# A change to a kernel

A Trainium2 kernel in Tile. Each change is traced through the code before it is run; then its result is given, and at the end why.

## The inputs

From the reference program:

~~~python
D_MODEL = 2048
BATCH = 1
SEQ = 512
DEPTH = 1
RW_HEADS = 16
RW_HEAD = 64
RW_DIM = RW_HEADS * RW_HEAD
DECAY_LORA = 96
ICLR_LORA = 96
GATE_LORA = 256
GN_EPS = 64e-5
ATT_HEADS = 16
ATT_KV_HEADS = 4
ATT_GROUP = ATT_HEADS // ATT_KV_HEADS
ATT_HEAD = 64
ATT_Q_DIM = ATT_HEADS * ATT_HEAD
ATT_KV_DIM = ATT_KV_HEADS * ATT_HEAD
WINDOW = 128
BLOCK = 128
D_FF = 5632
CONV_W = 3
RMS_EPS = 1e-6
NEG_BIG = -1e30
RW_SHIFT_COLS = 3 * RW_DIM + DECAY_LORA + ICLR_LORA + GATE_LORA
ATT_COLS = ATT_Q_DIM + 2 * ATT_KV_DIM
GATE_COLS = 2 * D_MODEL
IN_COLS = RW_SHIFT_COLS + ATT_COLS + GATE_COLS
kernel_name = "hybrid_rwkv7_swa_gated_convffn"
_drawn_inputs = setup_inputs
def setup_inputs(seed: int = 0) -> dict:
    key = jax.random.key(seed)
    ks = jax.random.split(key, 26)
    f32 = jnp.float32
    L = DEPTH
    nrm = lambda k, shape, s: jax.random.normal(k, shape, f32) * s
    return {
        "x": nrm(ks[0], (BATCH, SEQ, D_MODEL), 1.0),
        "norm1_g": 1.0 + nrm(ks[1], (L, D_MODEL), 0.02),
        "w_in": nrm(ks[2], (L, D_MODEL, IN_COLS), D_MODEL ** -0.5),
        "rw_mu": jax.random.uniform(ks[3], (L, RW_SHIFT_COLS), f32),
        "rw_w0": jax.random.uniform(ks[4], (L, RW_DIM), f32, -6.0, -1.0),
        "rw_w2": nrm(ks[5], (L, DECAY_LORA, RW_DIM), 0.1 * DECAY_LORA ** -0.5),
        "rw_a0": nrm(ks[6], (L, RW_DIM), 0.5),
        "rw_a2": nrm(ks[7], (L, ICLR_LORA, RW_DIM), ICLR_LORA ** -0.5),
        "rw_g2": nrm(ks[8], (L, GATE_LORA, RW_DIM), GATE_LORA ** -0.5),
        "rw_k_k": 0.85 + nrm(ks[9], (L, RW_DIM), 0.02),
        "rw_k_a": 1.0 + nrm(ks[10], (L, RW_DIM), 0.02),
        "rw_r_k": nrm(ks[11], (L, RW_HEADS, RW_HEAD), 0.1),
        "rw_gn_w": 1.0 + nrm(ks[12], (L, RW_DIM), 0.02),
        "rw_gn_b": nrm(ks[13], (L, RW_DIM), 0.02),
        "q_norm_g": 1.0 + nrm(ks[14], (L, ATT_HEAD), 0.02),
        "k_norm_g": 1.0 + nrm(ks[15], (L, ATT_HEAD), 0.02),
        "attn_sinks": nrm(ks[16], (L, ATT_HEADS), 0.5),
        "w_branch": nrm(ks[17], (L, RW_DIM + ATT_Q_DIM, D_MODEL), RW_DIM ** -0.5),
        "w_out": nrm(ks[18], (L, D_MODEL, D_MODEL), D_MODEL ** -0.5),
        "norm2_g": 1.0 + nrm(ks[19], (L, D_MODEL), 0.02),
        "w_up": nrm(ks[20], (L, D_MODEL, 2 * D_FF), D_MODEL ** -0.5),
        "conv_w": nrm(ks[21], (L, CONV_W, 2 * D_FF), CONV_W ** -0.5),
        "conv_b": nrm(ks[22], (L, 2 * D_FF), 0.02),
        "w_down": nrm(ks[23], (L, D_FF, D_MODEL), D_FF ** -0.5),
    }
def setup_inputs(seed=0):
    import zlib
    import numpy as np
    out = dict(_drawn_inputs(seed))
    spreads = {}
    factors = {'norm1_g': 4.031,
     'rw_w2': 64.0,
     'rw_k_k': 200.0,
     'rw_k_a': 8.0,
     'rw_gn_w': 200.0,
     'rw_gn_b': 200.0,
     'q_norm_g': 200.0,
     'k_norm_g': 200.0,
     'attn_sinks': 31.4,
     'norm2_g': 32.272,
     'conv_b': 32.296}
    for name, (base, spread) in spreads.items():
        noise = np.random.default_rng([zlib.crc32(name.encode()), seed]).standard_normal(out[name].shape)
        drawn = base * np.exp(spread * noise) if base else spread * noise
        out[name] = __import__('jax').numpy.asarray(drawn.astype(out[name].dtype))
    for name, factor in factors.items():
        out[name] = (out[name] * factor).astype(out[name].dtype)
    return out
~~~

## The kernel

This version passes the check below. Parts that the changes do not touch are left out, as marked.

~~~python
from contextlib import ExitStack
import concourse.bass as bass
import concourse.tile as tile
import numpy as np
from concourse import mybir
from concourse._compat import with_exitstack
F32 = mybir.dt.float32
F32R = mybir.dt.float32r
F16 = mybir.dt.float16
I32 = mybir.dt.int32
AF = mybir.ActivationFunctionType
ALU = mybir.AluOpType
AX = mybir.AxisListType
PSUM = bass.MemoryType.PSUM
DRAM = bass.MemoryType.DRAM
P = 128
S = 512
NT = S // P
HD = 64
C = 64
NCH = S // C
BLK = 128
WIN = 128
RMS_EPS = 1e-6
GN_EPS = 64e-5
SQE = float(np.exp(-0.5))
LEVELS = (1, 2, 4, 8, 16, 32)
SG = 4096.0
GATES_PER_PAIR = 3
# ... lines 30 to 47 left out
        for nm, n in (
            ("r", self.RW), ("k", self.RW), ("v", self.RW), ("wd", self.DL), ("ad", self.AL),
            ("gd", self.GL), ("q", self.QD), ("ka", self.KVD), ("va", self.KVD),
            ("zr", self.D), ("za", self.D),
        ):
            setattr(self, "c_" + nm, c)
            c += n
    def z_tiles(self):
        c = []
        for t in range(self.NKV):
            c += [self.c_ka + t * P, self.c_va + t * P]
        c += [self.c_q + t * P for t in range(self.NQ)]
        c += [self.c_wd, self.c_ad] + [self.c_gd + t * P for t in range(self.GL // P)]
        for p in range(self.NP):
            c += [getattr(self, "c_" + n) + p * P for n in "krv"]
        return c + [self.c_zr + t * P for t in range(2 * self.NK)]
CONST_PARTS = (
# ... lines 65 to 68 left out
CONST_AT = {}
# ... lines 70 to 73 left out
NCONST = _at
def shape_constants():
    out = np.zeros((P, NCONST), np.float32)
    def put(nm, a):
        o, n = CONST_AT[nm]
        out[:, o : o + n] = a
# ... lines 80 to 83 left out
    both = np.concatenate([s < t, s < t, s <= t, s <= t], axis=1)
    at_home = np.tile(np.repeat((i // C)[:, None] == np.arange(2)[None, :], C, axis=1), 2)
# ... lines 86 to 94 left out
    same = si // C == ti // C
# ... lines 96 to 102 left out
PROWS = {}
def param_rows(d):
    rows, at = {}, 0
    for nm, n in (
        ("mu", 3 * d.NP), ("a0", d.NP), ("k_k", d.NP), ("k_a", d.NP), ("r_k", d.NP), ("gn_w", d.NP),
        ("gn_b", d.NP), ("n1g", d.NK), ("n2g", d.NK), ("mugd", d.GL // P), ("muwd", 1), ("muad", 1),
        ("qg", 1), ("kg", 1),
    ):
        rows[nm] = at
        at += n
    assert at <= P
    return rows
@with_exitstack
def block_kernel(ctx: ExitStack, tc: tile.TileContext, d: Dims, a: dict, out: bass.AP):
    nc = tc.nc
    act, dve, pool, pe, sync = nc.scalar, nc.vector, nc.gpsimd, nc.tensor, nc.sync
    NK, NP, NQ, NKV, NF = d.NK, d.NP, d.NQ, d.NKV, d.NF
    const = ctx.enter_context(tc.tile_pool(name="const", bufs=1))
    dram = ctx.enter_context(tc.tile_pool(name="scratch", bufs=1, space=DRAM))
    o_rw_d = [dram.tile([P, S], F32, name=f"o_rw_d{p}") for p in range(NP)]
    o_at_d = dram.tile([d.QD, S], F32, name="o_at_d")
    gate_d = dram.tile([2 * d.D, S], F32, name="gate_d")
    x1_d = dram.tile([S, d.D], F32, name="x1_d")
    DH = d.D // 2
    NB = {"o": NK // 4, "dn": NF // 4}
    right_d = {w: [dram.tile([7, P, 2, S // 2], F32, name=f"h_{w}{j}") for j in range(n)] for w, n in NB.items()}
    sum_d = {w: {m: [dram.tile([2, P, DH], F32, name=f"{m}_{w}{j}") for j in range(n)] for m in ("s1", "s2", "s3", "s4")}
             for w, n in NB.items()}
    ident = const.tile([P, P], F32, name="ident")
    sync.dma_start(ident, a["cst"][:, :P])
    ncv = 2 * NF
    par = const.tile([P, P + 4 * ncv], F32, name="par")
    abc = ExitStack()
    cstp = abc.enter_context(tc.tile_pool(name="cstp", bufs=1))
    cst = cstp.tile([P, NCONST - P], F32, name="cst")
    omu = cstp.tile([P, P], F32, name="omu")
    xd = a["x"]
    GF = 4
    BIG = max(NK * S, 4 * GF * S)
    big1 = abc.enter_context(tc.tile_pool(name="big1", bufs=1))
    xin = ExitStack()
    p0 = xin.enter_context(tc.tile_pool(name="x0", bufs=1))
    xt = [p0.tile([P, d.D], F32, name=f"xi{t}") for t in range(NT)]
    for t in range(NT):
        sync.dma_start(xt[t], xd[t * P : (t + 1) * P])
    K = {nm: cst[:, o - P : o - P + n] for nm, (o, n) in CONST_AT.items() if o}
    PR = param_rows(d)
    pcol = par[:, :P]
    cw = par[:, P:].rearrange("p (j n) -> p j n", j=4)
    sinkb = cstp.tile([P, d.HQ], F32, name="sinkb")
    half = cstp.tile([P, 3, NP], F32, name="half")
    qgs = cstp.tile([P, 1], F32, name="qgs")
    def col(nm, i=0):
        return pcol[:, PR[nm] + i : PR[nm] + i + 1]
    def rsqrt_small(pl, ss, scale, eps, mx=None):
        n = ss.shape[-1]
        tl = [pl.tile([P, 8], F32, name=f"rq{i}", tag=f"rq{i}", bufs=2)[:, :n] for i in range(3)]
# ... lines 160 to 173 left out
    def free(ins):
        return ins
    def split(hi, lo, src, pin=free):
        pin(act.activation(hi, src, AF.Copy))
        pin(dve.tensor_tensor(lo, src, hi.bitcast(F32) if hi.dtype == F32R else hi, op=ALU.subtract))
    def quarter(w, src, c):
        return sum_d[w][src][c] if isinstance(src, str) else a["w_" + w][src[0], src[1], 2 * c : 2 * c + 2]
# ... lines 181 to 188 left out
    def sums_along():
        if not jobs:
            return lambda: None
        w, (n, first, second), c, q = jobs.pop(0)
        dst = sum_d[w][n][c][q]
        pin(sync.dma_start(dst, quarter(w, first, c)[q], max_dma_last_dim=4096))
        return lambda: pool.dma_start(dst, quarter(w, second, c)[q], accum_op=ALU.add, max_dma_last_dim=4096)
    wp = {"n": 0, "step": 3}
    def open_weights(stack, nraw, nhl, side):
        wp["raw"] = stack.enter_context(tc.tile_pool(name="wraw", bufs=nraw, side=side, reuse_waits="tile"))
        wp["hl"] = stack.enter_context(tc.tile_pool(name="whl", bufs=nhl, side=side, reuse_waits="tile"))
    def load_w(src, pl=None, bufs=None, pin=free):
        nk, ncol = src.shape[1:]
        n = nk * ncol
        raw = wp["raw"].tile([P, 512], F32, name="raw", tag="raw")[:, :n].rearrange("p (k c) -> p k c", c=ncol)
        wp["last"] = sync.dma_start(raw, src)
        hi, lo = ((pl or wp["hl"]).tile([P, 512], F32R, name=nm, tag=nm, bufs=bufs)[:, :n].rearrange("p (k c) -> p k c", c=ncol)
                  for nm in ("whi", "wlo"))
        pin(act.activation(hi, raw, AF.Copy))
        pin(dve.tensor_tensor(lo, raw, hi.bitcast(F32), op=ALU.subtract))
# ... lines 209 to 214 left out
    def project(acc, src, xhi, xlo):
        nk = src.shape[1]
        for k0 in range(0, nk, 4):
            n = min(4, nk - k0)
            whi, wlo = load_w(src[:, k0 : k0 + n])
            for j in range(n):
                k = k0 + j
                first, last = k == 0, k == nk - 1
                pe.matmul(acc, whi[:, j], xhi[:, k], start=first, stop=False)
                pe.matmul(acc, whi[:, j], xlo[:, k], start=False, stop=False)
                pe.matmul(acc, wlo[:, j], xhi[:, k], start=False, stop=last)
# ... lines 226 to 231 left out
    def big(pl, nm, tag, dt=F32R):
        return pl.tile([P, BIG], dt, name=nm, tag=tag)
    def by_k(t, n=NK):
        return t[:, : n * S].rearrange("p (k s) -> p k s", s=S)
    pa = ExitStack()
    open_weights(pa, 4, 4, "right")
    if True:
# ... lines 239 to 241 left out
        accp = pa.enter_context(tc.tile_pool(name="accA", bufs=3, space=PSUM, side="right", reuse_waits="tile"))
        heads = [accp.tile([P, S], F32, name="acc", tag="acc") for _ in range(2)]
        first = dict(zip((d.c_ka, d.c_va), heads))
        with tc.tile_pool(name="x0_ps", bufs=5, space=PSUM) as ps0:
            ssum = p0.tile([P, NT], F32, name="ssum")
            HT = NT // 2
            for t in range(NT):
                sq = p0.tile([P, d.D], F32, name="sqx", tag="sqx", bufs=1)
                act.activation(sq, xt[t], AF.Square, accum_out=ssum[:, t : t + 1])
            def scales(h):
                return rsqrt_small(p0, ssum[:, h * HT : (h + 1) * HT], 1.0 / d.D, RMS_EPS)
            def scaled(h, t, r, eng):
                x = xt[h * HT + t]
                if eng is dve:
                    pin(dve.tensor_scalar(x, x, r[:, t : t + 1], None, op0=ALU.mult))
                else:
                    pin(act.activation(x, x, AF.Copy, scale=r[:, t : t + 1]))
            def columns(h, k):
                hs = slice(h * HT * P, (h + 1) * HT * P)
                ps = ps0.tile([P, HT * P], F32, name="ps_x", tag="x")
                for t in range(HT):
                    pin(pe.transpose(ps[:, t * P : (t + 1) * P], xt[h * HT + t][:, k * P : (k + 1) * P], ident))
                g = col("n1g", k)
                pin(act.activation(xhi[:, k, hs], ps, AF.Identity, scale=g))
                pin(dve.scalar_tensor_tensor(xlo[:, k, hs], ps, g, xhi[:, k, hs].bitcast(F32), op0=ALU.mult, op1=ALU.subtract))
            def weights(i, k):
                ws[i].append(load_w(zt[(d.c_ka, d.c_va)[i]][:, k : k + 4], p0, 2 * NK // 4, pin))
            def half_mm(i, h, k):
                hs = slice(h * HT * P, (h + 1) * HT * P)
                whi, wlo = (w[:, k % 4] for w in ws[i][k // 4])
                for j, (l, r) in enumerate(((whi, xhi), (whi, xlo), (wlo, xhi))):
                    pin(pe.matmul(heads[i][:, hs], l, r[:, k, hs], start=h == 0 and k + j == 0,
                                  stop=k == NK - 1 and j == 2, skip_group_check=True))
# ... lines 275 to 299 left out
        def ztile(c0):
            if c0 in first:
                return first.pop(c0)
            acc = accp.tile([P, S], F32, name="acc", tag="acc")
            project(acc, zt[c0], xhi, xlo)
            return acc
        gp = pa.enter_context(tc.tile_pool(name="gate", bufs=1, side="right"))
        gates = list(range(2 * NK))
        def emit_gate():
            if not gates:
                return
            i = gates.pop(0)
            acc = ztile(d.c_zr + i * P)
            g = gp.tile([P, S], F32, name="gt", tag="gt")
            act.activation(g, acc, AF.Tanh, scale=0.5)
            act.dma_start(gate_d[i * P : (i + 1) * P], g)
        def head_stats(ps, sq):
            dst = ps[:, 0 : 2 * NT].rearrange("p (h t) -> p t h", h=2)
            for t in range(NT):
                pe.matmul(dst[:, t], sq[:, t * P : (t + 1) * P], K["sel2"], start=True, stop=True)
        def head_rows(pl, ps, rs, tag="lg", bufs=1):
            pe.transpose(ps[0 : 2 * NT, 0:P], rs, ident)
            sm = pl.tile([2 * NT, P], F32, name="rsT", tag="rsT", bufs=2)
            dve.tensor_copy(sm, ps[0 : 2 * NT, 0:P])
            rd = dram.tile([2 * NT, P], F32, name="rsd", tag="rsd", bufs=4)
            sync.dma_start(rd, sm)
            rb = pl.tile([P, S], F32, name="rsb", tag=tag, bufs=bufs)
            src = rd.rearrange("(h t) c -> h (t c)", h=2)
            for h in range(2):
                sync.dma_start(rb[h * HD : (h + 1) * HD], src[h : h + 1].to_broadcast([HD, S]))
            return rb
        with ExitStack() as pt:
            ap_ = pt.enter_context(tc.tile_pool(name="att", bufs=1, reuse_waits="tile"))
            sps = pt.enter_context(tc.tile_pool(name="sc_ps", bufs=1, space=PSUM, reuse_waits="tile"))
            mps = pt.enter_context(tc.tile_pool(name="mi_ps", bufs=3, space=PSUM, reuse_waits="tile"))
            def small():
                return mps.tile([P, S], F32, name="mi", tag="mi")
            unscaled = []
            def finish():
                if unscaled:
                    dst, z, rb, then = unscaled.pop()
                    pin(dve.tensor_tensor(dst, z, rb, op=ALU.mult))
                    then()
            def qk_norm(acc, gain, dst, then=lambda: None):
                z = ap_.tile([P, S], F32, name="zq", tag="zq", bufs=3)
                dve.tensor_scalar(z, acc, gain, None, op0=ALU.mult)
                sq = ap_.tile([P, S], F32, name="sqq", tag="sqq", bufs=2)
                act.activation(sq, acc, AF.Square)
                ps = small()
                head_stats(ps, sq)
                rs = rsqrt_small(ap_, ps[:, 0 : 2 * NT], 1.0 / HD, RMS_EPS)
                rb = head_rows(ap_, small(), rs, bufs=2)
                finish()
                unscaled.append((dst, z, rb, then))
            NHK = d.KVD // HD
            khl = [[ap_.tile([P, S], F32R, name=f"k{e}{h}") for e in ("hi", "lo")] for h in range(NHK)]
            vt = ap_.tile([P, NT, d.KVD], F32, name="vt")
            for t in range(NKV):
                acc = ztile(d.c_ka + t * P)
                kn = ap_.tile([P, S], F32, name="kn", tag="kn", bufs=2)
                def copies(t=t, kn=kn):
                    parts = [ap_.tile([P, S], F32R, name=f"kn{e}", tag=f"kn{e}") for e in ("hi", "lo")]
                    split(*parts, kn)
                    for h in range(2):
                        for i, part in enumerate(parts):
                            for e in range(2):
                                pool.dma_start(khl[2 * t + h][i][e * HD : (e + 1) * HD].bitcast(F32),
                                               part[h * HD : (h + 1) * HD].bitcast(F32))
                qk_norm(acc, col("kg"), kn, copies)
                acc = ztile(d.c_va + t * P)
                vf = ap_.tile([P, S], F32, name="vf", tag="zq", bufs=3)
# ... lines 371 to 375 left out
            GQ = d.HQ // NHK
            def queries(g):
                qn = []
                for j in range(GQ // 2):
                    acc = ztile(d.c_q + (g * GQ // 2 + j) * P)
                    q = ap_.tile([P, S], F32, name="qn", tag="qn", bufs=2)
                    st = [ap_.tile([P, S], F32R, name=f"q{e}{j}", tag=f"q{e}{j}", bufs=2) for e in range(2)]
                    def stacked(q=q, st=st):
                        for e in range(2):
                            own, other = (slice(x * HD, (x + 1) * HD) for x in (e, 1 - e))
                            act.activation(st[e][own], q[own], AF.Copy)
                            dve.tensor_tensor(st[e][other], q[own], st[e][own].bitcast(F32), op=ALU.subtract)
# ... lines 388 to 391 left out
            for g in range(NHK):
# ... lines 393 to 398 left out
                oT = ap_.tile([P, GQ // 2, S], F32, name="oT", tag="oT", bufs=2)
                for n in range(NT):
# ... lines 401 to 403 left out
                    scp = [sps.tile([P, GQ // 2, 2 * BLK], F32, name=f"scp{e}", tag=f"scp{e}") for e in range(2)]
# ... lines 405 to 409 left out
                    sc = ap_.tile([P, GQ, 2 * BLK], F32, name="sc", tag="sc", bufs=2)
                    pr_ = ap_.tile([P, GQ, 2 * BLK], F32, name="pr", tag="pr", bufs=2)
# ... lines 412 to 415 left out
                    st = ap_.tile([P, 4, GQ], F32, name="st", tag="st", bufs=2)
# ... lines 417 to 428 left out
                    pT = ap_.tile([P, 2, GQ, BLK], F32, name="pT", tag="pT", bufs=2)
# ... lines 430 to 443 left out
                    ot = ap_.tile([P, GQ, HD], F32, name="ot", tag="ot", bufs=2)
# ... lines 445 to 451 left out
        with ExitStack() as pr:
            lp = pr.enter_context(tc.tile_pool(name="lora", bufs=1, reuse_waits="tile"))
            zp_ = pr.enter_context(tc.tile_pool(name="zpad", bufs=1, reuse_waits="tile"))
            bd = pr.enter_context(tc.tile_pool(name="bd", bufs=1, reuse_waits="tile"))
            wk = pr.enter_context(tc.tile_pool(name="wk", bufs=1, reuse_waits="tile"))
            blk = pr.enter_context(tc.tile_pool(name="blk_ps", bufs=3, space=PSUM, reuse_waits="tile"))
            chn = pr.enter_context(tc.tile_pool(name="chn_ps", bufs=2, space=PSUM, reuse_waits="tile"))
            zpads = []
            for i in range(2):
                z = zp_.tile([P, S + 1], F32, name=f"zpad{i}")
                pool.memset(z[:, 0:1], 0.0)
                zpads.append(z)
            def shifted(acc, mucol, dst, i):
                z = zpads[i]
                act.activation(z[:, 1:], acc, AF.Identity, scale=pcol[:, mucol : mucol + 1])
                dve.scalar_tensor_tensor(dst, acc, omu[:, mucol : mucol + 1], z[:, 0:S], op0=ALU.mult, op1=ALU.add)
            def wtile(tag, bufs=1):
                return wk.tile([P, S], F32, name=tag, tag=tag, bufs=bufs)
            def bulk():
                return blk.tile([P, S], F32, name="bulk", tag="bulk")
            NG = d.GL // P
            thw = lp.tile([P, S], F32, name="thw")
            ads = lp.tile([P, 1 + NG, S], F32, name="ads")
# ... lines 475 to 491 left out
            def bdtile(nm):
                t = bd.tile([P, NCH, P], F32, name=nm)
                pool.memset(t[0:C, :, C:P], 0.0)
                pool.memset(t[C:P, :, 0:C], 0.0)
                return t
            BX = bdtile("BX")
            BKK = bd.tile([P, NCH, P], F32, name="BKK")
            BAR = bd.tile([P, NCH, 2, 2, C], F32, name="BAR")
            pool.memset(BAR[0:C, :, :, 1], 0.0)
            pool.memset(BAR[C:P, :, :, 0], 0.0)
            MO, MD = (bd.tile([P, NCH, P], F32, name=n) for n in ("MO", "MD"))
            KD = bdtile("KD")
            SS, UU, VV, KV = (bd.tile([P, NCH, C], F32, name=n) for n in ("SS", "UU", "VV", "KV"))
            Et = bd.tile([P, NCH, C + 1], F32, name="Et")
            pool.memset(Et[:, :, 0:1], 1.0)
            going = bd.tile([P, S // 2], F32, name="going")
            pool.memset(going, 1.0)
            pool.memset(going.rearrange("p (n c) -> p n c", c=C)[:, :, 0:1], 0.0)
            AI = bd.tile([P, 2, NCH, P], F16, name="AI")
            BT = bd.tile([P, 2, NCH, P], F16, name="BT")
            def r3(ap, c=C):
                return ap.rearrange("p (n c) -> p n c", c=c)
            HV = ((0, C), (C, P))
            def fill(dst, src3, eng=None):
                for i, (lo, hi) in enumerate(HV):
                    if i == 0:
                        act.activation(dst[lo:hi, :, lo:hi], src3[lo:hi], AF.Copy)
                    else:
                        dve.tensor_copy(dst[lo:hi, :, lo:hi], src3[lo:hi])
            def lora(ps, w, lo, hi):
                for i in range(lo, hi):
                    pe.matmul(ps, w[:, i], ads[:, i], start=i == lo, stop=i == hi - 1)
            def early(p):
                wl = lp.tile([P, 2 + NG, P], F32, name="wl", tag="wl", bufs=2)
# ... lines 526 to 573 left out
            def late(p, st):
# ... lines 575 to 577 left out
                for h, (lo, hi) in enumerate(HV):
                    ol, oh = HV[1 - h]
                    hs = slice(lo, hi)
                    dve.tensor_tensor(BKK[hs, :, lo:hi], kb3[hs], Ei3[hs], op=ALU.mult)
                    dve.tensor_tensor(BKK[hs, :, ol:oh], k23[hs], Ei3[hs], op=ALU.mult)
                    dve.scalar_tensor_tensor(BAR[hs, :, 0, h], kk3[hs], -1.0, Eex[hs], op0=ALU.mult, op1=ALU.mult)
                    dve.tensor_tensor(BAR[hs, :, 1, h], rz3[hs], Ein[hs], op=ALU.mult)
                ee = wk.tile([P, NCH], F32, name="ee", tag="ee")
                act.activation(ee, Et[:, :, C], AF.Copy)
                XIW = wk.tile([P, 4, NCH, C], F16, name="XIW", tag="rhl")
                X = XIW[:, 0:2]
                CH = C // 2
                IW = XIW[:, 2].rearrange("p n (e c) -> p n e c", e=2)
                tt = wk.tile([P, NCH, C], F32, name="tt", tag="dd")
                HN = NCH // 2
                def mb(nm, n, h=None):
                    m = K[nm] if h is None else K[nm][h[0] : h[1]]
                    return m.unsqueeze(1).to_broadcast([m.shape[0], n, m.shape[-1]])
                BKE = wk.tile([P, NCH, P], F32, name="BKE", tag="BKE")
                dve.tensor_tensor(BKE, BKK, ee.unsqueeze(2).to_broadcast([P, NCH, P]), op=ALU.mult)
                OA = wk.tile([P, NCH, P], F32, name="OA", tag="ko")
                for n0 in range(0, NCH, 2):
                    ps = bulk()
                    for j in range(2):
                        pe.matmul(ps[:, j * 4 * C : (j + 1) * 4 * C], BKK[:, n0 + j],
                                  BAR[:, n0 + j].rearrange("p a h c -> p (a h c)"), start=True, stop=True)
                    pq = ps.rearrange("p (n a c) -> p n a c", n=2, a=2)
                    for t, a, nm in ((BX, 0, "own"), (OA, 0, "other"), (MD, 1, "own"), (MO, 1, "other")):
                        dve.tensor_tensor(t[:, n0 : n0 + 2], pq[:, :, a], mb(nm, 2)[:, :, a * P : (a + 1) * P], op=ALU.mult)
                for g in range(2):
                    ns = slice(g * HN, (g + 1) * HN)
                    for h, (lo, hi) in enumerate(HV):
                        dve.tensor_tensor(tt[lo:hi, ns], BX[lo:hi, ns, lo:hi], mb("m1", HN, (lo, hi)), op=ALU.mult)
                    dve.tensor_tensor(tt[:, ns], tt[:, ns], mb("istack", HN), op=ALU.add)
                    split(X[:, 0, ns], X[:, 1, ns], tt[:, ns])
                    ps = bulk().rearrange("p (n c) -> p n c", c=P)
                    for j in range(HN):
                        pe.transpose(ps[:, j], BX[:, g * HN + j], ident)
                    at_ = wk.tile([P, HN, P], F32, name="at_", tag="at_")
                    dve.scalar_tensor_tensor(at_, ps, SG, mb("idsg", HN), op0=ALU.mult, op1=ALU.add)
                    split(AI[:, 0, ns], AI[:, 1, ns], at_)
                    act.activation(BX[0:C, ns, 0:C], tt[0:C, ns], AF.Copy, scale=1.0 / SG)
                    dve.tensor_scalar(BX[C:P, ns, C:P], tt[C:P, ns], 1.0 / SG, None, op0=ALU.mult)
                    for i in range(2):
                        dve.tensor_tensor(BT[:, i, ns], AI[:, i, ns], mb("t1bd", HN), op=ALU.mult)
                def bulk_mm(dst, l, r):
                    ps = bulk()
                    for n in range(NCH):
                        pe.matmul(r3(ps)[:, n], l(n), r(n), start=True, stop=True)
                    act.activation(dst, r3(ps), AF.Copy)
                ps = bulk()
                for t in range(NT):
                    ts = slice(t * P, (t + 1) * P)
                    pe.transpose(ps[:, ts], vz[:, ts], ident)
                vm = wk.tile([P, NCH], F32, name="vm", tag="vm")
                dve.reduce_sum(vm, r3(ps), axis=AX.X)
                dve.tensor_scalar(vm, vm, -1.0 / HD, None, op0=ALU.mult)
                for a, (fl, fh) in enumerate(HV):
                    for h in range(2):
                        ol, oh = HV[1 - h]
                        dve.tensor_tensor(VV[ol:oh, a::2], r3(ps)[fl:fh, h::2],
                                          vm[fl:fh, h::2].unsqueeze(2).to_broadcast([C, NT, C]), op=ALU.add)
                GV = wk.tile([P, NCH, C], F32, name="GV", tag="yt")
                bulk_mm(GV, lambda n: OA[:, n], lambda n: VV[:, n])
                for g in range(2):
                    ns = slice(g * HN, (g + 1) * HN)
                    ps = bulk().rearrange("p (n c) -> p n c", c=P)
                    for j in range(HN):
                        pe.transpose(ps[:, j], BKE[:, g * HN + j], ident)
                    if g == 0:
                        KO = wk.tile([P, NCH, P], F32, name="KO", tag="ko")
                        pool.memset(KO[0:C, :, 0:C], 0.0)
                        pool.memset(KO[C:P, :, C:P], 0.0)
                    for h, (lo, hi) in enumerate(HV):
                        ol, oh = HV[1 - h]
                        act.activation(KD[lo:hi, ns, lo:hi], ps[lo:hi, :, lo:hi], AF.Copy)
                        act.activation(KO[lo:hi, ns, ol:oh], ps[lo:hi, :, ol:oh], AF.Copy)
                bulk_mm(KV, lambda n: KO[:, n], lambda n: VV[:, n])
                def mm3(wt, both, high):
                    ps = bulk()
                    p4 = ps.rearrange("p (n e c) -> p n e c", n=NCH, e=2)
                    for n in range(NCH):
                        pe.matmul(ps[:, n * C : (n + 1) * C], wt[:, 0, n], both(n), start=True, stop=True)
                        pe.matmul(p4[:, n, 0], wt[:, 1, n], high(n), start=False, stop=True, skip_group_check=True)
                    t = wk.tile([P, NCH, C], F32, name="half_", tag="dd")[:, :, :CH]
                    act.activation(t, p4[:, :, 1], AF.Copy)
                    dve.tensor_tensor(t, t, p4[:, :, 0], op=ALU.add)
                    return t
                for m in LEVELS[1:]:
                    last = m == LEVELS[-1]
                    def altered(x):
                        return x.rearrange("p n (b a m) -> p n b a m", a=2, m=m)[:, :, :, 1]
                    def by_block(x):
                        return x.rearrange("p n (b m) -> p n b m", m=m)
                    xa = X.rearrange("p e n (b a m) -> p e n b a m", a=2, m=m)[:, :, :, :, 1]
                    t = mm3(AI, lambda n: xa[:, :, n], lambda n: xa[:, 0, n])
                    dve.tensor_tensor(by_block(t), by_block(t), altered(mb(f"m{m}", NCH)), op=ALU.mult)
                    split(IW[:, :, 0], IW[:, :, 1], t)
# ... lines 676 to 688 left out
                for n in range(NCH):
                    if n:
                        ps = chn.tile([P, C], F32, name="psG", tag="chn")
                        pe.matmul(ps, BAR[:, n, 0].rearrange("p h c -> p (h c)"), SS[:, n], start=True, stop=True)
                        G = wk.tile([P, C], F32, name="G", tag="G", bufs=2)
                        dve.tensor_tensor(G, GV[:, n], ps, op=ALU.add)
                    else:
                        G = GV[:, 0]
                    ps = chn.tile([P, C], F32, name="psU", tag="chn")
                    pe.matmul(ps, BX[:, n], G, start=True, stop=True)
                    act.activation(UU[:, n], ps, AF.Copy)
                    if n == NCH - 1:
                        break
                    if n:
                        dve.scalar_tensor_tensor(KV[:, n], SS[:, n], ee[:, n : n + 1], KV[:, n], op0=ALU.mult, op1=ALU.add)
                    ps = chn.tile([P, C], F32, name="psS", tag="chn")
                    pe.matmul(ps, KD[:, n], UU[:, n], start=True, stop=True)
                    dve.tensor_tensor(SS[:, n + 1], KV[:, n], ps, op=ALU.add)
                ps = bulk()
                for n in range(NCH):
                    dst = r3(ps)[:, n]
                    pe.matmul(dst, MO[:, n], VV[:, n], start=True, stop=False)
                    pe.matmul(dst, MD[:, n], UU[:, n], start=False, stop=n == 0)
                    if n:
                        pe.matmul(dst, BAR[:, n, 1].rearrange("p h c -> p (h c)"), SS[:, n], start=False, stop=True)
                yt = wk.tile([P, NCH, C], F32, name="yt", tag="yt")
                act.activation(yt, r3(ps), AF.Copy)
                return ag, bon, yt
            def final(p, st):
                ag, bon, yt = st
                sq = wk.tile([P, NCH, C], F32, name="gn", tag="gn")
                act.activation(sq, yt, AF.Square)
                ss = wk.tile([P, NCH], F32, name="ssy", tag="ssy")
                dve.reduce_sum(ss, sq, axis=AX.X)
                rs = rsqrt_small(wk, ss, 1.0 / HD, GN_EPS)
                yd = wk.tile([P, NT, 2, C], F32, name="yd", tag="ko")
                for a, (al, ah) in enumerate(HV):
                    for h, (lo, hi) in enumerate(HV):
                        dve.tensor_tensor(yd[al:ah, :, h], yt[lo:hi, a::2],
                                          rs[lo:hi, a::2].unsqueeze(2).to_broadcast([C, NT, C]), op=ALU.mult)
                ps = bulk()
                for t in range(NT):
# ... lines 731 to 746 left out
        xbp = xbs.enter_context(tc.tile_pool(name="xb", bufs=1, reuse_waits="tile"))
        tb = xbs.enter_context(tc.tile_pool(name="tb", bufs=4, reuse_waits="tile"))
        rhi, rlo = (xbp.tile([P, NP, S], F32R, name=f"r{e}") for e in ("hi", "lo"))
        with tc.tile_pool(name="ain", bufs=1, side="right", reuse_waits="tile") as ainp:
            ain = [ainp.tile([P, NQ // 2, S], F32, name=f"ain{i}") for i in range(2)]
            rin = [ainp.tile([P, S], F32, name=f"rin{i}") for i in range(NP)]
# ... lines 753 to 770 left out
    x1p = x1s.enter_context(tc.tile_pool(name="x1", bufs=1, side="right", reuse_waits="tile"))
    x1q = ExitStack()
    x1r = x1q.enter_context(tc.tile_pool(name="x1r", bufs=1, side="right", reuse_waits="tile"))
    xq = {(i, j): (x1r if (i, j) == (0, 1) else x1p).tile([P, NT // 2, DH], F32, name=f"x{i}{j}")
          for i in range(2) for j in range(2)}
    def x1(t, cs):
        i, j = cs.start // DH, t // (NT // 2)
        return xq[i, j][:, t % (NT // 2), cs.start - i * DH : cs.stop - i * DH]
    tcx = ExitStack()
    tcp = tcx.enter_context(tc.tile_pool(name="tcp", bufs=1, side="right", reuse_waits="tile"))
    KH = NK // 2
    TH = S // 2
    NQW = DH // S
    xyx = ExitStack()
    px = xyx.enter_context(tc.tile_pool(name="psX", bufs=1, space=PSUM, reuse_waits="tile"))
    RIGHT_AT = {"b11": 0, "b21": 1, "b22": 2, "t1": 3, "t3": 4, "t2": 5, "t4": 6}
    def factors(dst, even, odd, part, pin=free):
        h11, h12, h21, h22 = (x[:, j * TH : (j + 1) * TH] for x in (even, odd) for j in range(2))
        t1, t3, t2, t4 = (dst[:, i] for i in range(4))
        if part == 0:
            pin(dve.tensor_tensor(t1, h11, h12, op=ALU.subtract))
            pin(dve.tensor_tensor(t3, h22, h12, op=ALU.subtract))
        else:
            pin(dve.scalar_tensor_tensor(t2, t1, -1.0, h22, op0=ALU.mult, op1=ALU.subtract))
            pin(dve.scalar_tensor_tensor(t4, t2, -1.0, h21, op0=ALU.mult, op1=ALU.subtract))
    def store_factors(eng, w, pair, even, odd, tq, pin=free):
        c, q = divmod(pair, 2)
        dst = right_d[w][c]
        pin(eng.dma_start(dst[0, :, q], even[:, :TH]))
        pin(eng.dma_start(dst[1:3, :, q].rearrange("n p s -> p n s"), odd.rearrange("p (n s) -> p n s", s=TH)))
        pin(eng.dma_start(dst[3:7, :, q].rearrange("n p s -> p n s"), tq))
    hps = ExitStack()
    hp = hps.enter_context(tc.tile_pool(name="hhlC", bufs=3, side="right", reuse_waits="tile"))
    wp["step"] = 12
    with ExitStack() as pbb:
        open_weights(pbb, 4, 4, "left")
        accp = pbb.enter_context(tc.tile_pool(name="accB", bufs=4, space=PSUM, side="right", reuse_waits="tile"))
        mp = pbb.enter_context(tc.tile_pool(name="mt", bufs=2, side="right", reuse_waits="tile"))
        XC = NT * d.D // NK
# ... lines 810 to 813 left out
        for m, i in order:
            hi, lo, r0, n, gi = parts[i]
            second = m in g
            if not second:
                g[m] = tb.tile([P, 2, S], F32, name="gin", tag="gin")
# ... lines 819 to 824 left out
            acc = accp.tile([P, S], F32, name="acc", tag="acc")
# ... lines 826 to 834 left out
            if second:
                dve.tensor_tensor(g[m][:, 0], g[m][:, 0], g[m][:, 1], op=ALU.add)
                if m % 2:
                    mt = [g[m + e][:, 0] for e in (-1, 0)]
                    tq = mp.tile([P, 4, TH], F32, name="tq", tag="tq")
# ... lines 840 to 844 left out
    PRODUCTS = (
# ... lines 846 to 853 left out
    hlp = ctx.enter_context(tc.tile_pool(name="hlD", bufs=3, reuse_waits="tile"))
    rwp = ctx.enter_context(tc.tile_pool(name="rawD", bufs=6, reuse_waits="tile"))
    WC = KH * P
    def raw_tile(nm="raw", n=6):
        return rwp.tile([P, WC], F32, name=nm, tag=nm, bufs=n)
    def banks(pl, nm):
        return [[pl.tile([P, S], F32, name=f"{nm}{t}{q}") for q in range(NQW)] for t in range(NT // 2)]
    def fetch(w, i, c, pl, pin=free):
        hr = pl.tile([P, 2, TH], F32, name="hraw", tag="hraw")
        pin(sync.dma_start(hr, right_d[w][c][RIGHT_AT[PRODUCTS[i][3]]]))
        hhi, hlo = (pl.tile([P, 2, TH], F32R, name=f"h{e}", tag=f"h{e}") for e in ("hi", "lo"))
        return lambda: split(hhi, hlo, hr, pin), hhi, hlo
    def steps_of(w, i, acc, c, pl, got=None):
# ... lines 867 to 870 left out
        for q in range(2):
            wr = raw_tile()
            sync.dma_start(wr, quarter(w, src, c)[q])
            whi, wlo = (hlp.tile([P, WC], F32R, name=f"w{e}", tag=f"w{e}") for e in ("hi", "lo"))
# ... lines 875 to 899 left out
    bqp = upx.enter_context(tc.tile_pool(name="bqA", bufs=1, reuse_waits="tile"))
    bq = {n: [bqp.tile([P, KH, TH], F32R, name=f"{n}{i}") for i in range(2)] for n in ("b11", "b21")}
    NCC = d.D // S
    ssp = tcp.tile([P, NT, NCC], F32, name="ssp")
    q11, q12, q21, q22 = (xq[i, j] for i in range(2) for j in range(2))
    tpx = ExitStack()
    def row_done(i, t, cc, cs):
        sq = sqp.tile([P, S], F32, name="sqc", tag="sqc", bufs=2)
        act.activation(sq, x1(t, cs), AF.Square, accum_out=ssp[:, t, cc : cc + 1])
        (act if i == 6 else pool).dma_start(x1_d[t * P : (t + 1) * P, cs], x1(t, cs))
    def norm_scale(h):
        ss = tcp.tile([P, NT // 2], F32, name=f"ss{h}")
        dve.reduce_sum(ss, ssp[:, 2 * h : 2 * h + 2], axis=AX.X)
        return rsqrt_small(tcp, ss, 1.0 / d.D, RMS_EPS)
    def normalise(h):
        r = norm_scale(h)
        for i in range(2):
            for t in range(NT // 2):
                part = xq[i, h][:, t]
                if t:
                    act.activation(part, part, AF.Copy, scale=r[:, t : t + 1])
                else:
                    dve.tensor_scalar(part, part, r[:, t : t + 1], None, op0=ALU.mult)
    def diagonals(h):
        r = norm_scale(h)
        dg = [tcp.tile([P, P], F32, name=f"dg{t}") for t in range(NT // 2)]
        for t in range(NT // 2):
            dve.tensor_scalar(dg[t], ident, r[:, t : t + 1], None, op0=ALU.mult)
        return dg
    def transposed(tps, i, q, dg=None):
        pss = []
        for k in range(KH):
            if k % 2 == 0:
                pss.append(tps.tile([P, 2, TH], F32, name="ps_t", tag="tp"))
# ... lines 934 to 946 left out
    def halves(t):
        return t.rearrange("p (a k) s -> p a (k s)", a=2)
    def split_q(n, q):
        hi, lo = (halves(x) for x in bq[n])
        act.activation(hi, q, AF.Copy)
        dve.tensor_tensor(lo, q, hi.bitcast(F32), op=ALU.subtract)
    us = []
    dve.tensor_scalar(cw[:, 0:3, NF:], cw[:, 0:3, NF:], -1.0, None, op0=ALU.mult)
    NPRE = 4
    class Block:
        def __init__(self, f):
            self.f, self.w, self.hl = f, {}, {}
        def load(self, n):
            f, w = self.f, self.w
            at = {"p11": (0, 0), "p12": (0, 1), "a11": (0, 0), "a12": (0, 1), "s3": (0, 0), "s1": (1, 0), "a22": (1, 1)}
            w[n] = raw_tile("a11", 2) if n in ("a11", "p11") else raw_tile()
            sync.dma_start(w[n], a["w_up"][(f, *at[n])])
            if n in ("s3", "s1"):
                pool.dma_start(w[n], a["w_up"][f, 1, int(n == "s1")], accum_op=ALU.add)
        def sums(self, n):
            w = self.w
            if n in ("P6", "P3"):
                t = w["a11"]
                pin(dve.tensor_tensor(t, t, w["s1" if n == "P6" else "a12"], op=ALU.add))
        def parts(self, n):
            one = "ap"[self.f < NPRE]
            t = self.w[{"P1": one + "11", "P2": one + "12", "P7": "s3", "P6": "a11", "P5": "s1", "Q4": "a22", "P3": "a11"}[n]]
            hi, lo = (hlp.tile([P, WC], F32R, name=f"w{e}", tag=f"w{e}") for e in ("hi", "lo"))
            pin(act.activation(hi, t, AF.Copy))
            pin(dve.tensor_tensor(lo, t, hi.bitcast(F32), op=ALU.subtract))
            self.hl[n] = hi, lo
        def mm(self, n):
            if n == "P1":
                x = ups.tile([P, S], F32, name="X", tag="X")
                self.X = x[:, :TH]
                self.Z = x[:, TH:] if self.f < NPRE else upy.tile([P, S], F32, name="Z", tag="Y")[:, :TH]
            if n == "P7":
                self.Y = upy.tile([P, S], F32, name="Y", tag="Y")[:, :TH]
# ... lines 985 to 993 left out
        def out(self, n):
            X, Y, Z = self.X, getattr(self, "Y", None), self.Z
            if n == "P7":
                return
            if n == "P1" and self.f < NPRE:
                self.t1 = up.tile([P, TH], F32, name="t1", tag="t1", bufs=NPRE)
# ... lines 1000 to 1010 left out
        def conv(self, part):
# ... lines 1012 to 1014 left out
            if part < 4:
# ... lines 1016 to 1018 left out
                if j == 0:
                    self.c = getattr(self, "c", {})
                    t = self.c[i] = upc.tile([P, S], F32, name=f"c{i}", tag=f"c{i}", bufs=3 - i)
# ... lines 1022 to 1030 left out
            else:
                if part == 5:
                    self.tq = upc.tile([P, 4, TH], F32, name="tq", tag="tq", bufs=2)
                factors(self.tq, B[f - 1].c[0], self.c[0], part - 5, pin)
        def keep(self):
            store_factors(act, "dn", self.f // 2, B[self.f - 1].c[0], self.c[0], self.tq, pin)
    B = [Block(f) for f in range(NF)]
# ... lines 1038 to 1058 left out
    def issue_loads():
        while queue and (queue[0][2] is None or queue[0][2] in ready):
            f, n, _ = queue.pop(0)
            B[f].load(n)
    later = []
    def some_later(n):
        for _ in range(n):
            if later:
                later.pop(0)()
    def prep(i, n=1):
        if i < len(steps):
            f, nm = steps[i]
            B[f].sums(nm)
            some_later(1)
            B[f].parts(nm)
            some_later(n - 1)
            ready.add((f, nm))
            issue_loads()
        else:
            some_later(n)
# ... lines 1079 to 1091 left out
    with tc.tile_pool(name="sqp", bufs=1, side="right", reuse_waits="tile") as sqp:
        yx = ExitStack()
        py = yx.enter_context(tc.tile_pool(name="psY", bufs=1, space=PSUM, side="right", reuse_waits="tile"))
        acc = {"X": banks(px, "X"), "Y": banks(py, "Y")}
        for i in range(len(PRODUCTS)):
            nm = PRODUCTS[i][0]
            last = i == len(PRODUCTS) - 1
            if last:
                yx.close()
                tps = tpx.enter_context(tc.tile_pool(name="tpD", bufs=4, space=PSUM, side="right", reuse_waits="tile"))
# ... lines 1102 to 1117 left out
    bqp = upx.enter_context(tc.tile_pool(name="bqB", bufs=1, reuse_waits="tile"))
    bq.update({n: [bqp.tile([P, KH, TH], F32R, name=f"{n}{i}") for i in range(2)] for n in ("b22", "t1", "t3", "t2", "t4")})
    up = upx.enter_context(tc.tile_pool(name="upw", bufs=1, side="left", reuse_waits="tile"))
    psx = ExitStack()
    ups = psx.enter_context(tc.tile_pool(name="upps", bufs=4, space=PSUM, reuse_waits="tile"))
# ... lines 1123 to 1140 left out
    upy = psx.enter_context(tc.tile_pool(name="uppy", bufs=4, space=PSUM, side="right", reuse_waits="tile"))
# ... lines 1142 to 1151 left out
    upu = upx.enter_context(tc.tile_pool(name="upu", bufs=1, side="left", reuse_waits="tile"))
    for i in range(2):
        u = upu.tile([P, 2, S + 2], F32, name=f"u{i}")
# ... lines 1155 to 1157 left out
    upc = upcx.enter_context(tc.tile_pool(name="upc", bufs=1, side="right", reuse_waits="tile"))
    hp0 = upcx.enter_context(tc.tile_pool(name="hhl0", bufs=1, side="right", reuse_waits="tile"))
# ... lines 1160 to 1170 left out
    def row_out(i, t, cc, cs):
        (sync if cc % 2 else act).dma_start(out[t * P : (t + 1) * P, cs], xa[:, t, cs])
    with ExitStack() as pd:
        pxy = pd.enter_context(tc.tile_pool(name="psD", bufs=1, space=PSUM, reuse_waits="tile"))
        acc = {n: banks(pxy, n) for n in "XY"}
        for i in range(len(PRODUCTS)):
            nm = PRODUCTS[i][0]
            for c in range(NB["dn"]):
                if i == 0 and c == 1:
# ... lines 1180 to 1184 left out
                    hp0 = pd.enter_context(tc.tile_pool(name="hhl", bufs=3, reuse_waits="tile"))
                    xp = pd.enter_context(tc.tile_pool(name="xacc", bufs=1, reuse_waits="tile"))
                    xa = xp.tile([P, NT, d.D], F32, name="xa")
# ... lines 1188 to 1191 left out
_INS = ["x", "w_in", "rw_w0", "rw_w2", "rw_a2", "rw_g2", "attn_sinks", "w_branch", "w_out", "w_up", "w_down"]
_ALL = _INS + [
# ... lines 1194 to 1201 left out
    def put(nm, x):
        x = np.asarray(x).reshape(-1)
        w = P if x.size % P == 0 else x.size
        rows[pr[nm] : pr[nm] + x.size // w, :w] = x.reshape(-1, w)
    mu, at = v["rw_mu"], 0
    for nm, n in (("mu", 3 * d.RW), ("muwd", d.DL), ("muad", d.AL), ("mugd", d.GL)):
        put(nm, mu[at : at + n])
        at += n
    for nm, k in (("a0", "rw_a0"), ("k_k", "rw_k_k"), ("k_a", "rw_k_a"), ("r_k", "rw_r_k"), ("gn_w", "rw_gn_w"),
                  ("gn_b", "rw_gn_b"), ("n1g", "norm1_g"), ("n2g", "norm2_g")):
        put(nm, v[k])
    for nm, k in (("qg", "q_norm_g"), ("kg", "k_norm_g")):
# ... lines 1214 to 1217 left out
    def tiles(w, cols):
        return np.stack([w[:, c : c + P].reshape(-1, P, P).transpose(1, 0, 2).reshape(P, -1) for c in cols])
    arrays["w_z"] = tiles(arrays.pop("w_in"), d.z_tiles())
    for nm, src in (("w_o", "w_out"), ("w_dn", "w_down")):
# ... lines 1222 to 1238 left out
def build(nc, arrays, d):
    aps = {
        k: nc.dram_tensor(f"in_{k}_dram", v.shape, mybir.dt.from_np(v.dtype), kind="ExternalInput").ap()
        for k, v in arrays.items()
    }
    out = nc.dram_tensor("out_0_dram", (S, d.D), F32, kind="ExternalOutput").ap()
    with tile.TileContext(nc) as tc:
        block_kernel(tc, d, aps, out)
def kernel(**inputs):
    import concourse.bacc as _bacc
    from concourse.bass_utils import run_bass_kernel_spmd as _run
    nc = _bacc.Bacc("TRN2", target_bir_lowering=False, num_devices=1)
    arrays, d = prepare(inputs)
    build(nc, arrays, d)
    r = _run(nc, [{f"in_{k}_dram": v for k, v in arrays.items()}], core_ids=[0])
    return r.results[0]["out_0_dram"].reshape(np.shape(inputs["x"]))
~~~

## The check

Each version is built for the chip and then run in the instruction-level simulator with its race detector on. The run must end, and the outputs must be finite and agree with the reference within bounds. A version can fail by a data race, a semaphore race, a deadlock, NaN or inf, wrong values, a read of memory that it has not written, or a refusal by the build. The simulator fills memory that was never written with NaN and refuses most reads of bytes that still belong to an earlier tile. Tile gives a tile its slot at its first write; tiles of one tag take their slots in the order in which the code first writes them, while other ready work may be reordered; a deadlock over slots is found when the kernel is built.

## Change 1, to the kernel above

~~~diff
--- before.py
+++ after.py
@@ -499,7 +499,8 @@
             BAR = bd.tile([P, NCH, 2, 2, C], F32, name="BAR")
             pool.memset(BAR[0:C, :, :, 1], 0.0)
             pool.memset(BAR[C:P, :, :, 0], 0.0)
-            MO, MD = (bd.tile([P, NCH, P], F32, name=n) for n in ("MO", "MD"))
+            MD = bd.tile([P, NCH, P], F32, name="MD")
+            AM = bd.tile([P, NCH, 2, C], F32, name="AM")
             KD = bdtile("KD")
             SS, UU, VV, KV = (bd.tile([P, NCH, C], F32, name=n) for n in ("SS", "UU", "VV", "KV"))
             Et = bd.tile([P, NCH, C + 1], F32, name="Et")
@@ -595,15 +596,19 @@
                     return m.unsqueeze(1).to_broadcast([m.shape[0], n, m.shape[-1]])
                 BKE = wk.tile([P, NCH, P], F32, name="BKE", tag="BKE")
                 dve.tensor_tensor(BKE, BKK, ee.unsqueeze(2).to_broadcast([P, NCH, P]), op=ALU.mult)
-                OA = wk.tile([P, NCH, P], F32, name="OA", tag="ko")
                 for n0 in range(0, NCH, 2):
                     ps = bulk()
                     for j in range(2):
                         pe.matmul(ps[:, j * 4 * C : (j + 1) * 4 * C], BKK[:, n0 + j],
                                   BAR[:, n0 + j].rearrange("p a h c -> p (a h c)"), start=True, stop=True)
                     pq = ps.rearrange("p (n a c) -> p n a c", n=2, a=2)
-                    for t, a, nm in ((BX, 0, "own"), (OA, 0, "other"), (MD, 1, "own"), (MO, 1, "other")):
-                        dve.tensor_tensor(t[:, n0 : n0 + 2], pq[:, :, a], mb(nm, 2)[:, :, a * P : (a + 1) * P], op=ALU.mult)
+                    for t, a in ((BX, 0), (MD, 1)):
+                        dve.tensor_tensor(t[:, n0 : n0 + 2], pq[:, :, a], mb("own", 2)[:, :, a * P : (a + 1) * P], op=ALU.mult)
+                    for h, (lo, hi) in enumerate(HV):
+                        rs = slice(*HV[1 - h])
+                        mk = K["other"].rearrange("p (a c) -> p a c", a=2)[rs, :, lo:hi]
+                        dve.tensor_tensor(AM[lo:hi, n0 : n0 + 2], pq[rs, :, :, lo:hi],
+                                          mk.unsqueeze(1).to_broadcast([C, 2, 2, C]), op=ALU.mult)
                 for g in range(2):
                     ns = slice(g * HN, (g + 1) * HN)
                     for h, (lo, hi) in enumerate(HV):
@@ -620,10 +625,14 @@
                     dve.tensor_scalar(BX[C:P, ns, C:P], tt[C:P, ns], 1.0 / SG, None, op0=ALU.mult)
                     for i in range(2):
                         dve.tensor_tensor(BT[:, i, ns], AI[:, i, ns], mb("t1bd", HN), op=ALU.mult)
+                def heads_mm(dst, l, r, start, stop):
+                    for h, (lo, hi) in enumerate(HV):
+                        w = l[lo:hi] if l.shape[-1] == C else l[lo:hi, lo:hi]
+                        pe.matmul(dst[lo:hi], w, r[lo:hi], start=start, stop=stop, skip_group_check=True)
                 def bulk_mm(dst, l, r):
                     ps = bulk()
                     for n in range(NCH):
-                        pe.matmul(r3(ps)[:, n], l(n), r(n), start=True, stop=True)
+                        heads_mm(r3(ps)[:, n], l(n), r(n), True, True)
                     act.activation(dst, r3(ps), AF.Copy)
                 ps = bulk()
                 for t in range(NT):
@@ -633,25 +642,22 @@
                 dve.reduce_sum(vm, r3(ps), axis=AX.X)
                 dve.tensor_scalar(vm, vm, -1.0 / HD, None, op0=ALU.mult)
                 for a, (fl, fh) in enumerate(HV):
-                    for h in range(2):
-                        ol, oh = HV[1 - h]
-                        dve.tensor_tensor(VV[ol:oh, a::2], r3(ps)[fl:fh, h::2],
+                    for h, (lo, hi) in enumerate(HV):
+                        dve.tensor_tensor(VV[lo:hi, a::2], r3(ps)[fl:fh, h::2],
                                           vm[fl:fh, h::2].unsqueeze(2).to_broadcast([C, NT, C]), op=ALU.add)
                 GV = wk.tile([P, NCH, C], F32, name="GV", tag="yt")
-                bulk_mm(GV, lambda n: OA[:, n], lambda n: VV[:, n])
+                bulk_mm(GV, lambda n: AM[:, n, 0], lambda n: VV[:, n])
                 for g in range(2):
                     ns = slice(g * HN, (g + 1) * HN)
                     ps = bulk().rearrange("p (n c) -> p n c", c=P)
                     for j in range(HN):
                         pe.transpose(ps[:, j], BKE[:, g * HN + j], ident)
                     if g == 0:
-                        KO = wk.tile([P, NCH, P], F32, name="KO", tag="ko")
-                        pool.memset(KO[0:C, :, 0:C], 0.0)
-                        pool.memset(KO[C:P, :, C:P], 0.0)
+                        KO = wk.tile([P, NCH, C], F32, name="KO", tag="ko")
                     for h, (lo, hi) in enumerate(HV):
                         ol, oh = HV[1 - h]
                         act.activation(KD[lo:hi, ns, lo:hi], ps[lo:hi, :, lo:hi], AF.Copy)
-                        act.activation(KO[lo:hi, ns, ol:oh], ps[lo:hi, :, ol:oh], AF.Copy)
+                        act.activation(KO[ol:oh, ns], ps[lo:hi, :, ol:oh], AF.Copy)
                 bulk_mm(KV, lambda n: KO[:, n], lambda n: VV[:, n])
                 def mm3(wt, both, high):
                     ps = bulk()
@@ -707,10 +713,10 @@
                 ps = bulk()
                 for n in range(NCH):
                     dst = r3(ps)[:, n]
-                    pe.matmul(dst, MO[:, n], VV[:, n], start=True, stop=False)
-                    pe.matmul(dst, MD[:, n], UU[:, n], start=False, stop=n == 0)
+                    heads_mm(dst, AM[:, n, 1], VV[:, n], True, False)
+                    heads_mm(dst, MD[:, n], UU[:, n], False, n == 0)
                     if n:
-                        pe.matmul(dst, BAR[:, n, 1].rearrange("p h c -> p (h c)"), SS[:, n], start=False, stop=True)
+                        heads_mm(dst, BAR[:, n, 1].rearrange("p h c -> p (h c)"), SS[:, n], False, True)
                 yt = wk.tile([P, NCH, C], F32, name="yt", tag="yt")
                 act.activation(yt, r3(ps), AF.Copy)
                 return ag, bon, yt
~~~

### Trace

1. The hunks in order.
   - `bd` pool: `MO` [P, 8, 128] goes and `AM` [P, 8, 2, 64] comes; `MD` stays.
   - Product loop: `OA` (tag `ko`) goes. `BX` and `MD` keep the "own" mask. `AM` takes rows `HV[1 - h]` of the PSUM bank into partitions `lo:hi`.
   - `heads_mm` is new: two matmuls of K = 64, M = 64, N = 64, also used by `bulk_mm`.
   - `VV` moves from `ol:oh` to `lo:hi`, and `GV` reads `AM[:, n, 0]`.
   - `KO` (tag `ko`) shrinks to [P, 8, 64], loses its memsets and is written across partition halves.
   - Output sum: three `heads_mm` calls per chunk, into one bank.

2. Layout of the product. `BKK[hs, :, lo:hi]` holds head h's `kb3` part and `BKK[hs, :, ol:oh]` its `k23` part. `BAR[hs, :, a, h]` is nonzero only for its own head; the opposite halves are memset to 0. In the result, the columns `lo:hi` of either `a` therefore hold kb-times-own in rows `lo:hi` and k-times-own in rows `ol:oh`. Old `OA` kept rows `ol:oh`, columns `lo:hi`. New `AM[lo:hi]` reads `pq[rs, :, :, lo:hi]` with `rs = HV[1 - h]`, which is the same block. For h = 0, rows 64:128 and columns 0:64 go to partitions 0:64. For h = 1, rows 0:64 and columns 64:128 go to 64:128.

3. Are the shapes and mask right? `ps` is 512 wide, so `pq` is [P, 2, 2, 128] and its slice [64, 2, 2, 64]. `AM[lo:hi, n0 : n0 + 2]` is [64, 2, 2, 64]. The old code sliced the mask with `a * P : (a + 1) * P`, and `both` concatenates four blocks of 64, so "other" is 256 wide. `mk` is [64, 2, 64], broadcast to [64, 2, 2, 64]. The lines that build "other" itself are partly left out, but its former use required it to keep exactly the off-home blocks. The operand has three free dims, the same number as `altered(mb(...))` in the level loop. n0 = 0, 2, 4, 6 fill all eight chunks of both halves, so no part of `AM` is read unwritten.

4. Are the operands legal for VectorE? One input is in PSUM and one in SBUF, both starting at partition `rs.start` (64 or 0); the output is fp32 in SBUF at `lo`. There are not two PSUM inputs, nor two SBUF inputs in different quadrants. Moving a 64-row half is what the former `VV[ol:oh, a::2]` from `r3(ps)[fl:fh]` did when a = h. The operands comply.

5. `VV`. Transposing `vz` gives tokens on rows and `2t + h` in `r3`. Chunk `2t + a` has its tokens in rows `fl:fh`. `VV[lo:hi, a::2]` thus holds head h's values for chunk 2t + a. The four (a, h) pairs cover both halves and both chunk parities. Every printed reader (`GV`, `KV`, the `AM[:, n, 1]` product) now uses the home layout. Lines 676 to 688 are left out; no reader there is assumed.

6. `GV`. For n = 0, `AM[:, 0, 0]` has last dim 64, so `w = l[lo:hi]`. h = 0 contracts partitions 0:64 of `AM` with `VV[0:64]` and writes rows 0:64; h = 1 does the same with 64:128. Old output rows `lo:hi` were the sum over `ol:oh` of the same numbers, with zeros elsewhere. The results agree for n = 0, 4 and 7.

7. `KO`. The transposed `BKE` has rows `lo:hi`, columns `ol:oh` holding k of head 1 - h. It goes to `KO[ol:oh, ns]`, shape [64, 4, 64], that head's home. g = 0 and g = 1 cover chunks 0:4 and 4:8, and h covers both halves, so all of `KO` is written before `bulk_mm(KV, ...)`. The removed memsets only filled blocks that no longer exist. ScalarE reads PSUM and writes SBUF here, which is permitted; the Trainium skill does not say anything against its output starting at another quadrant.

8. `MD` and `BAR` in `heads_mm`. Both are 128 wide, so `w = l[lo:hi, lo:hi]`. The own block of `MD` is rows and columns `lo:hi`; `BAR[:, n, 1]` flattened as (h c) has head h at that block. `UU` and `SS` remain with head h on `lo:hi`, as `BX`, `GV`, `KD` and `KV` are. The dropped blocks were zeros.

9. Accumulation bits. At n = 0, the two `AM` matmuls start, one on quadrants 0-1 and one on 2-3. The Trainium skill's PSUM page states that `first_mm` clears bits over the bank times the quadrants written, and not data. h = 1's start therefore leaves h = 0's bits alone. The `MD` pair adds onto columns 0:64. At n = 1 the start clears the bits again, after chunk 0 is complete; columns 64:128 are overwritten and then added to twice. At n = 7 it is the same. Matmuls complete in order on TensorE. No partial sum is lost.

10. Can the halves collide in one bank? h = 0 has row start 0 and output partition 0, and h = 1 has 64 and 64, so they are different row tiles and may overlap in time. The skill's PSUM page quotes a guide saying different row tiles may not access one bank at the same time, while the measured error is for one bank × quadrant. Here row tile 0 always writes quadrants 0-1 and row tile 64 always 2-3, across `AM`, `MD` and `BAR` alike. Two different row tiles never share a quadrant, and each partition's bank is a separate RAM. The measured collision condition is not met, yet a detector that went by whole banks would flag these lines. This stays the principal risk.

11. Full-array work beside it. The preceding full-array transposes write other `bulk()` tiles. When a slot is reused, its ScalarE or VectorE reader stands between the old and new matmuls, and the new tile waits for its release.

12. Tags and space. `AM` is 8·2·64·4 = 4096 bytes, as `MO` was. Tag `ko` now holds `KO` (2048 bytes) and `yd` (2048 bytes), down from 4096. The order `KO`, then `yd`, has no overlapping lives: `KV` consumes `KO` before `final` writes `yd`. `AM` is one buffer reused over p; its next writes are ordered after the old matmuls by tracked dependencies. The local name `rs` in `late` hides nothing that is read there in print.

13. Weighing. Values, coverage, layout, bits and space all close. The riskiest new access is the pair of matmuls from row tiles 0 and 64 into one PSUM bank. It is closed by `pe.matmul(dst[lo:hi], w, r[lo:hi], ...)`, which keeps each row tile on its own two quadrants. The forecast is a pass, with a bank conflict as the main alternative.

Verdict before the run: it passes the check (chance of passing: 70 in 100).

### Result

The version passed the check. It also gave the right result on a Trainium2 chip.

## Why change 1 passed

A near version failed with a data race:

~~~text
PsumBankConflict: PSUM bank conflict (core 0): PE WRITE(bulk_3997) and the earlier PE WRITE(bulk_3997) both use PSUM bank 2, partitions 0-31, and nothing orders them: the earlier instruction is PE instruction #2157 and engine PE is only synchronized with PE instructions through #2153. PSUM collision: two Tensor Engine matmuls from different row tiles (stationary operands at SBUF partitions 0 and 64, tiling mode 64x64) write the same PSUM bank quadrant (partitions 0-63 and 0-63) without ordering. The PE array runs different row tiles of one tiling mode concurrently; on trn2 this is NRT error 1004 (PSUM_COLLISION) at 4 or more fp32 columns per matmul and silently wrong sums at 1-2 columns.
[cut]
~~~

From that version to this one (the hunks that bear on the fault; 2 others are left out):

~~~diff
--- before.py
+++ after.py
@@ -603,6 +603,11 @@
                                   BAR[:, n0 + j].rearrange("p a h c -> p (a h c)"), start=True, stop=True)
                     pq = ps.rearrange("p (n a c) -> p n a c", n=2, a=2)
-                    for t, a, nm in ((BX, 0, "own"), (OA, 0, "other"), (MD, 1, "own"), (MO, 1, "other")):
-                        dve.tensor_tensor(t[:, n0 : n0 + 2], pq[:, :, a], mb(nm, 2)[:, :, a * P : (a + 1) * P], op=ALU.mult)
+                    for t, a in ((BX, 0), (MD, 1)):
+                        dve.tensor_tensor(t[:, n0 : n0 + 2], pq[:, :, a], mb("own", 2)[:, :, a * P : (a + 1) * P], op=ALU.mult)
+                    for h, (lo, hi) in enumerate(HV):
+                        rs = slice(*HV[1 - h])
+                        mk = K["other"].rearrange("p (a c) -> p a c", a=2)[rs, :, lo:hi]
+                        dve.tensor_tensor(AM[lo:hi, n0 : n0 + 2], pq[rs, :, :, lo:hi],
+                                          mk.unsqueeze(1).to_broadcast([C, 2, 2, C]), op=ALU.mult)
                 for g in range(2):
                     ns = slice(g * HN, (g + 1) * HN)
@@ -621,12 +626,12 @@
                     for i in range(2):
                         dve.tensor_tensor(BT[:, i, ns], AI[:, i, ns], mb("t1bd", HN), op=ALU.mult)
-                def quarters(dst, l, r, other, start, stop):
+                def heads_mm(dst, l, r, start, stop):
                     for h, (lo, hi) in enumerate(HV):
-                        rl, rh = HV[1 - h if other else h]
-                        pe.matmul(dst[lo:hi], l[rl:rh, lo:hi], r[rl:rh], start=start, stop=stop, skip_group_check=True)
+                        w = l[lo:hi] if l.shape[-1] == C else l[lo:hi, lo:hi]
+                        pe.matmul(dst[lo:hi], w, r[lo:hi], start=start, stop=stop, skip_group_check=True)
                 def bulk_mm(dst, l, r):
                     ps = bulk()
                     for n in range(NCH):
-                        quarters(r3(ps)[:, n], l(n), r(n), True, True, True)
+                        heads_mm(r3(ps)[:, n], l(n), r(n), True, True)
                     act.activation(dst, r3(ps), AF.Copy)
                 ps = bulk()
@@ -638,10 +643,9 @@
                 dve.tensor_scalar(vm, vm, -1.0 / HD, None, op0=ALU.mult)
                 for a, (fl, fh) in enumerate(HV):
-                    for h in range(2):
-                        ol, oh = HV[1 - h]
-                        dve.tensor_tensor(VV[ol:oh, a::2], r3(ps)[fl:fh, h::2],
+                    for h, (lo, hi) in enumerate(HV):
+                        dve.tensor_tensor(VV[lo:hi, a::2], r3(ps)[fl:fh, h::2],
                                           vm[fl:fh, h::2].unsqueeze(2).to_broadcast([C, NT, C]), op=ALU.add)
                 GV = wk.tile([P, NCH, C], F32, name="GV", tag="yt")
-                bulk_mm(GV, lambda n: OA[:, n], lambda n: VV[:, n])
+                bulk_mm(GV, lambda n: AM[:, n, 0], lambda n: VV[:, n])
                 for g in range(2):
                     ns = slice(g * HN, (g + 1) * HN)
@@ -650,11 +654,9 @@
                         pe.transpose(ps[:, j], BKE[:, g * HN + j], ident)
                     if g == 0:
-                        KO = wk.tile([P, NCH, P], F32, name="KO", tag="ko")
-                        pool.memset(KO[0:C, :, 0:C], 0.0)
-                        pool.memset(KO[C:P, :, C:P], 0.0)
+                        KO = wk.tile([P, NCH, C], F32, name="KO", tag="ko")
                     for h, (lo, hi) in enumerate(HV):
                         ol, oh = HV[1 - h]
                         act.activation(KD[lo:hi, ns, lo:hi], ps[lo:hi, :, lo:hi], AF.Copy)
-                        act.activation(KO[lo:hi, ns, ol:oh], ps[lo:hi, :, ol:oh], AF.Copy)
+                        act.activation(KO[ol:oh, ns], ps[lo:hi, :, ol:oh], AF.Copy)
                 bulk_mm(KV, lambda n: KO[:, n], lambda n: VV[:, n])
                 def mm3(wt, both, high):
@@ -712,8 +714,8 @@
                 for n in range(NCH):
                     dst = r3(ps)[:, n]
-                    quarters(dst, MO[:, n], VV[:, n], True, True, False)
-                    quarters(dst, MD[:, n], UU[:, n], False, False, n == 0)
+                    heads_mm(dst, AM[:, n, 1], VV[:, n], True, False)
+                    heads_mm(dst, MD[:, n], UU[:, n], False, n == 0)
                     if n:
-                        quarters(dst, BAR[:, n, 1].rearrange("p h c -> p (h c)"), SS[:, n], False, False, True)
+                        heads_mm(dst, BAR[:, n, 1].rearrange("p h c -> p (h c)"), SS[:, n], False, True)
                 yt = wk.tile([P, NCH, C], F32, name="yt", tag="yt")
                 act.activation(yt, r3(ps), AF.Copy)
~~~

The risky place is the final sum in `late`, where the `AM`, `MD` and `BAR` products accumulate in one PSUM bank as 64×64 matmuls. `heads_mm` issues `pe.matmul(dst[lo:hi], w, r[lo:hi], ...)`. Stationary rows 0:64 always write partitions 0:64, and rows 64:128 always write 64:128. `AM[lo:hi, ...]`, `VV[lo:hi, a::2]` and `KO[ol:oh, ns]` place each head's data in its own half first, so no operand needs the other half.

The near version kept `MO` and `VV` crossed. With `other` true, `quarters` took `rl, rh = HV[1 - h]`, so rows starting at 64 wrote partitions 0:64. The following `MD` call took rows starting at 0 and wrote the same partitions. The message names exactly this: stationary operands at 0 and 64, mode 64x64, partitions 0-63 and 0-63. Among the printed callers of `quarters`, only the final sum's `MO`, `MD` and `BAR` matmuls can form this pair, since `bulk_mm` always crossed and never mixed row tiles in a quadrant.

The deciding rule is in the PSUM page and the message: different row tiles of one tiling mode must not write one bank and quadrant unordered. In the kernel before the change, the full 128-row matmuls used no separate row tiles, which protected the same sum.

The trace in hindsight. The forecast was right. Step 10 decided it: both row tiles share the bank but never a quadrant, across `AM`, `MD` and `BAR`. One count in step 1 is loose: the output sum makes three `heads_mm` calls per chunk only for n > 0, and two at n = 0, because the `BAR` call stands under `if n:`. Nothing rests on that count. The pass settles step 10's doubt about a detector going by whole banks, and the correct chip run covers this pairing on silicon. It also settles step 7's ScalarE write into the other partition half. Step 3 rested on the left-out lines that build "other", and step 5 left open readers of `VV` in left-out lines; the correct values close both.

To carry over. When a full-array accumulation is split into 64×64 matmuls, list each one's stationary start partition against its output partitions over the whole group, and check that no bank quadrant is written from two row tiles without ordering.
